# A change to a kernel

A Trainium2 kernel in Tile for eight cores. Each change is traced through the code before it is run; then its result is given, and at the end why.

## The inputs

From the reference program:

~~~python
D_MODEL = 1024
BATCH = 1
SEQ = 512
DEPTH = 1
ATTN_HEADS = 8
ATTN_HEAD_DIM = 64
ATTN_WIDTH = ATTN_HEADS * ATTN_HEAD_DIM
GMLP_GROUPS = 8
GMLP_GROUP_DIM = 64
GMLP_WIDTH = GMLP_GROUPS * GMLP_GROUP_DIM
MIX_WIDTH = ATTN_WIDTH + GMLP_WIDTH
IN_COLS = 3 * ATTN_WIDTH + 2 * GMLP_WIDTH
Q_BLOCK = 128
GMLP_CHUNK = 128
PEER_HEADS = 8
PEER_N_KEYS = 128
PEER_N_EXPERTS = PEER_N_KEYS * PEER_N_KEYS
PEER_QUERY_DIM = 256
PEER_HALF = PEER_QUERY_DIM // 2
PEER_TOPK = 16
PEER_TOKEN_BLOCK = 128
PLE_DIM = 256
LN_EPS = 1e-5
DEEPNORM_ALPHA = (2.0 * DEPTH) ** 0.25
DEEPNORM_BETA = (8.0 * DEPTH) ** -0.25
kernel_name = "hybrid_sb_attn_gmlp_peer_deepnorm"
_drawn_inputs = setup_float32
def setup_float32(seed: int = 0) -> dict:
    key = jax.random.key(0)
    ks = jax.random.split(key, 24)
    f32 = jnp.float32
    n = lambda k, shape, s: jax.random.normal(k, shape, f32) * s
    L = DEPTH
    return {
        "x": n(ks[0], (BATCH, SEQ, D_MODEL), 1.0),
        "p": n(ks[1], (DEPTH, BATCH, SEQ, PLE_DIM), 1.0),
        "w_in": n(ks[2], (L, D_MODEL, IN_COLS), D_MODEL ** -0.5),
        "attn_out_g": 1.0 + n(ks[3], (L, ATTN_WIDTH), 0.05),
        "gmlp_vn_g": 1.0 + n(ks[4], (L, GMLP_WIDTH), 0.05),
        "gmlp_vn_b": n(ks[5], (L, GMLP_WIDTH), 0.02),
        "gmlp_ws": n(ks[6], (L, GMLP_GROUPS, GMLP_CHUNK, GMLP_CHUNK), GMLP_CHUNK ** -0.5),
        "gmlp_bs": 1.0 + n(ks[7], (L, GMLP_GROUPS, GMLP_CHUNK), 0.1),
        "gmlp_out_g": 1.0 + n(ks[8], (L, GMLP_WIDTH), 0.05),
        "w_out": n(ks[9], (L, MIX_WIDTH, D_MODEL), MIX_WIDTH ** -0.5 * DEEPNORM_BETA),
        "ln1_g": 1.0 + n(ks[10], (L, D_MODEL), 0.05),
        "ln1_b": n(ks[11], (L, D_MODEL), 0.02),
        "peer_wq": n(ks[12], (L, D_MODEL, PEER_HEADS * PEER_QUERY_DIM), D_MODEL ** -0.5),
        "peer_subkeys": n(ks[13], (L, PEER_HEADS, 2, PEER_N_KEYS, PEER_HALF), PEER_HALF ** -0.5),
        "peer_u": n(ks[14], (L, PEER_N_EXPERTS, D_MODEL), D_MODEL ** -0.5),
        "peer_v": n(ks[15], (L, PEER_N_EXPERTS, D_MODEL), DEEPNORM_BETA),
        "ln2_g": 1.0 + n(ks[16], (L, D_MODEL), 0.05),
        "ln2_b": n(ks[17], (L, D_MODEL), 0.02),
        "ple_wproj": n(ks[18], (L, PLE_DIM, D_MODEL), PLE_DIM ** -0.5 * DEEPNORM_BETA),
        "ple_wgate": n(ks[19], (L, D_MODEL, D_MODEL), D_MODEL ** -0.5),
        "ple_bgate": n(ks[20], (L, D_MODEL), 0.02),
        "ln3_g": 1.0 + n(ks[21], (L, D_MODEL), 0.05),
        "ln3_b": n(ks[22], (L, D_MODEL), 0.02),
    }
def setup_float32(seed=0):
    import zlib
    import numpy as np
    out = dict(_drawn_inputs(seed))
    spreads = {}
    factors = {'gmlp_vn_b': 3.793, 'ln2_b': 2.969, 'ple_bgate': 29.207, 'ln3_b': 2.835}
    for name, (base, spread) in spreads.items():
        noise = np.random.default_rng([zlib.crc32(name.encode()), seed]).standard_normal(out[name].shape)
        drawn = base * np.exp(spread * noise) if base else spread * noise
        out[name] = __import__('jax').numpy.asarray(drawn.astype(out[name].dtype))
    for name, factor in factors.items():
        out[name] = (out[name] * factor).astype(out[name].dtype)
    return out
def setup_inputs():
    return {k: jnp.asarray(v).astype(jnp.bfloat16) for k, v in setup_float32(0).items()}
~~~

## The kernel

This version passes the check below. Parts that the changes do not touch are left out, as marked.

~~~python
from concourse import mybir
import concourse.bass as bass
BF = mybir.dt.bfloat16
F32 = mybir.dt.float32
F16 = mybir.dt.float16
I32 = mybir.dt.int32
ALU = mybir.AluOpType
ACT = mybir.ActivationFunctionType
RG = [list(range(8))]
CORES = ("core_a", "core_b", "hbm")
ALPHA = 2.0 ** 0.25
EPS = 1e-5
def input_shard_spec():
    return {
        "p": (None, None, CORES, None),
        "gmlp_vn_g": (None, CORES),
        "gmlp_vn_b": (None, CORES),
        "gmlp_ws": (None, CORES, None, None),
        "gmlp_bs": (None, CORES, None),
        "peer_wq": (None, None, CORES),
        "peer_subkeys": (None, CORES, None, None, None),
        "peer_u": (None, CORES, None),
        "peer_v": (None, CORES, None),
    }
def kernel(tc, ins, outs):
    nc = tc.nc
    out = outs[0]
    pid = nc.sync.partition_id()
    with tc.tile_pool(name="sb", bufs=1) as sb, tc.psum_pool(name="ps", bufs=1) as ps:
        with tc.manual_schedule():
            _body(tc, nc, ins, out, pid, sb, ps)
def _body(tc, nc, ins, out, pid, sb, ps):
    def T(shape, dt, name, **kw):
        return sb.tile(shape, dt, name=name, **kw)
    def P(shape, dt, name, tag, bufs):
        return ps.tile(shape, dt, name=name, tag=tag, bufs=bufs)
    def Z(shape, name, dt=F32):
        return P(shape, dt, name, "z", 4)
    def M(shape, name, dt=F32):
        return P(shape, dt, name, "m", 2)
    def TP(shape, name, dt=BF):
        return P(shape, dt, name, "tp", 2)
    dma = nc.sync.dma_start
    def power(o, i, e, n=1):
        nc.gpsimd.tensor_tensor(out=o, in0=i, in1=expo[e][:, 0:n], op=ALU.pow)
    def variance(nm, v, pst, eps=0.0):
        nc.vector.tensor_scalar(out=nm, in0=pst[:], scalar1=-1.0, scalar2=None, op0=ALU.mult)
        nc.vector.scalar_tensor_tensor(out=v, in0=pst[:, 0:1], scalar=nm[:, 0:1], in1=nm[:, 1:2], op0=ALU.mult, op1=ALU.subtract)
        if eps:
            nc.vector.tensor_scalar(out=v, in0=v, scalar1=eps, scalar2=None, op0=ALU.add)
    def moments(pst, pair, st, eps=True):
        if eps:
            nc.tensor.matmul(pst[:], onesf[:], epsr[:], start=True, stop=False)
        for i, t in enumerate(st):
            nc.tensor.matmul(pst[:], pair, t, start=not eps and i == 0, stop=i == len(st) - 1)
# ... lines 56 to 65 left out
    def load_x(tt):
        dma(out=xf[:, tt, :], in_=xs[tt * 128:tt * 128 + 128, :])
    def load_win(slot, seg):
        dma(out=win[:, :, slot, :], in_=w3[:, :, bass.ds(pid * 64 + seg * 512, 64)])
# ... lines 70 to 78 left out
    def load_wor(k, gs=(0, 1)):
        for g in gs:
            dma(out=wor[g * 64:g * 64 + 64, k:k + 2, :], in_=wo2[g, :, k:k + 2, :])
    def load_wor1(k, g):
        dma(out=wor[g * 64:g * 64 + 64, k, :], in_=wo2[g, :, k, :])
# ... lines 84 to 93 left out
    def load_u(lo, hi):
        for a in range(lo, hi):
            dma(out=un[a // 8][:, a % 8, :], in_=u3[:, a, :])
# ... lines 97 to 103 left out
    skn = T([128, 2, 128], BF, "skn", tag="skn")
    wqn = T([128, 8, 256], BF, "wqn", tag="oa1")
    def load_small():
        for dh in range(2):
            dma(out=x_nat[dh * 64:dh * 64 + 64, :], in_=xs[bass.ds(pid * 64, 64), dh * 512:dh * 512 + 512])
        dma(out=skn[:], in_=ins["peer_subkeys"][0, 0].rearrange("p n k -> n p k"))
    def load_wqn(k):
        wq3 = ins["peer_wq"][0].rearrange("(k p) c -> p k c", p=128)
        dma(out=wqn[:, k:k + 4, :], in_=wq3[:, k:k + 4, :])
    gdma = nc.gpsimd.dma_start
    rows = {}
    def load_rows(names):
        for nm, tag in names:
            r = T([128, 512], BF, "r_" + nm, tag=tag)
            for dh in range(2):
                dma(out=r[dh * 64:dh * 64 + 64, :], in_=ins[nm][0, dh * 512:dh * 512 + 512].partition_broadcast(64))
            rows[nm] = r
    def load_rows4(names):
        for nm, tag in names:
            r = T([128, 256], BF, "r_" + nm, tag=tag)
            for c in range(4):
                dma(out=r[c * 32:c * 32 + 32, :], in_=ins[nm][0, c * 256:c * 256 + 256].partition_broadcast(32))
            rows[nm] = r
# ... lines 127 to 146 left out
    onesf = T([1, 128], F32, "onesf")
    nc.gpsimd.memset(onesf[:], 1.0)
    epsr = T([1, 2], F32, "epsr")
# ... lines 150 to 161 left out
    for i, nm in enumerate(("ln1_g", "ln1_b", "ln2_g", "ln2_b")):
# ... lines 163 to 168 left out
        sl = slice(h * 64, h * 64 + 64)
# ... lines 170 to 177 left out
    with tc.collective(replica_groups=RG, shared_outs=[t[:] for t in [stall, mixg, mixa] + x1A + [keyr]], sems=7) as cc:
        sems = list(cc.sems)
        def send(dst, src, **kw):
            s = sems.pop(0)
            inc = cc.remote_dma_broadcast_einops(dst, src, remote_sem=s, **kw)
            return lambda: cc.wait_inc(s, inc, acquire=[dst])
        pw = M([128, 512], "pw")
        def warm_up(n):
            for _ in range(n):
                nc.tensor.matmul(pw[:], warm[:, 0:128], warm[:], start=True, stop=True)
        def dummy(n):
            pd = TP([128, 512], "pd", F32)
            for _ in range(n):
                nc.tensor.matmul(pd[:], idb[:], wor[:, 0, 0:512], start=True, stop=True)
        warm_up(5)
        xT = T([128, 8, 512], BF, "xT", tag="gr01")
# ... lines 194 to 204 left out
        def natural(tt):
            for k in range(8):
                nc.tensor.matmul(psV[tt // 2][:, tt % 2, :], xT[:, k, tt * 128:tt * 128 + 128], win[:, k, 3:5, :], start=k == 0, stop=k == 7)
# ... lines 208 to 219 left out
        def gelu_v(i):
            nc.scalar.activation(er[:, 2 * i:2 * i + 2], psV[i][:, :, 64:128], ACT.Erf, scale=0.5 ** 0.5)
            for c in (2 * i, 2 * i + 1):
                nc.vector.scalar_tensor_tensor(out=gv[:, c], in0=er[:, c], scalar=1.0, in1=psV[i][:, c % 2, 64:128], op0=ALU.add, op1=ALU.mult, accum_out=gst[:, c, 0:1])
        def gelu_sq(i):
            for c in (2 * i, 2 * i + 1):
                nc.scalar.activation(gsq[:, c], gv[:, c], ACT.Square, scale=512.0 ** -0.5, accum_out=gst[:, c, 1:2])
        def score(i):
            w = 128 * i + 128
            z = Z([128, w], f"z{i}")
            nc.tensor.matmul(z[:], qT[0:64, i * 128:w], kT[0:64, 0:w], start=True, stop=False, skip_group_check=True)
            nc.tensor.matmul(z[:, i * 128:w], idb[:], zneg[:], start=False, stop=True, skip_group_check=True)
            nc.scalar.activation(om[:, i, 0:w], z[:], ACT.Sigmoid, scale=-1.0)
        def score3():
            for j in (1, 0):
                z = Z([128, 256], f"z3{j}")
                sl = slice(j * 256, j * 256 + 256)
                nc.tensor.matmul(z[:], qT[0:64, 384:512], kT[0:64, sl], start=True, stop=j == 0, skip_group_check=True)
                if j == 1:
                    nc.tensor.matmul(z[:, 128:256], idb[:], zneg[:], start=False, stop=True, skip_group_check=True)
                nc.scalar.activation(om[:, 3, sl], z[:], ACT.Sigmoid, scale=-1.0)
        def scan3():
            for j in (1, 0):
                sl = slice(j * 256, j * 256 + 256)
                nc.vector.tensor_tensor_scan(out=Rb[:, 3, sl][:, ::-1], data0=om[:, 3, sl][:, ::-1], data1=warm[:, 0:256], initial=1.0 if j else Rb[:, 3, 256:257], op0=ALU.mult, op1=ALU.max)
        at_ = T([128, 4, 512], F16, "at_", tag="gr2")
        def scan(i):
            w = 128 * i + 128
            nc.vector.tensor_tensor_scan(out=Rb[:, i, 0:w][:, ::-1], data0=om[:, i, 0:w][:, ::-1], data1=warm[:, 0:w], initial=1.0, op0=ALU.mult, op1=ALU.max)
        def diff(i, eng):
            w = 128 * i + 128
            eng.tensor_tensor(out=at_[:, i, 0:w], in0=Rb[:, i, 1:w + 1], in1=Rb[:, i, 0:w], op=ALU.subtract)
        pws = TP([128, 128], "pws")
        nc.tensor.transpose(pws[:], wsn[:], idb[:])
        pgo = TP([128, 8], "pgo")
        nc.tensor.transpose(pgo[:], gbo[:], idb[0:8, 0:8])
        wT = T([128, 128], BF, "wT")
# ... lines 257 to 262 left out
        scan(0)
        diff(0, nc.gpsimd)
        scan(1)
        diff(1, nc.gpsimd)
        gelu_v(0)
        score(2)
        natural(2)
        natural(3)
        scan(2)
        diff(2, nc.gpsimd)
        gelu_sq(0)
        nc.scalar.copy(vh[:, 0:2], psV[0][:, :, 0:64])
        gelu_v(1)
        score3()
        gelu_sq(1)
        def warm_up2(n):
            pd = Z([128, 512], "pd3")
            for _ in range(n):
                nc.tensor.matmul(pd[:], idb[:], wor[:, 0, 0:512], start=True, stop=True)
        aT = T([128, 4, 512], F16, "aT", tag="gr3")
        def av(i):
            pa = TP([128, 4, 128], f"pa{i}", F16)
            for j in range(i + 1):
                nc.tensor.transpose(pa[:, j], at_[:, i, j * 128:j * 128 + 128], idh[:])
            nc.scalar.copy(aT[:, 0:i + 1, i * 128:i * 128 + 128], pa[:, 0:i + 1])
        def half(ap, u):
            return ap.rearrange("p (r u t) -> p u r t", u=2, t=32)[:, u]
        def av2(i):
            for j in range(i + 1):
                for u in range(2):
                    nc.tensor.matmul(psO[u * 64:u * 64 + 64, i * 64:i * 64 + 64], vh[:, j, :], half(aT[:, j, i * 128:i * 128 + 128], u), start=j == 0, stop=j == i, skip_group_check=True)
        mixO = T([128, 256], F16, "mixO", tag="mixO")
        av(0)
        av(1)
        nc.scalar.copy(vh[:, 2:4], psV[1][:, :, 0:64])
        nc.scalar.preload_act_table(ACT.Gelu)
        rstall = send(stall[:], gst[:].rearrange("p a b -> p (a b)"), repeat="R p f -> S p R f")
# ... lines 300 to 309 left out
        for k in range(8):
            for u in range(2):
                nc.tensor.matmul(psB[u * 64:u * 64 + 64, :], win[:, k, 2, :], half(xT[:, k, :], u), start=k == 0, stop=k == 7)
        psO = M([128, 256], "psO")
        av(2)
        psG = Z([128, 256], "psG")
        def spatial_bias():
            for u in range(2):
                nc.tensor.matmul(psG[u * 64:u * 64 + 64, :], ones1[:], half(bsr[:], u).unsqueeze(1).to_broadcast([1, 4, 2, 32]), start=True, stop=False, skip_group_check=True)
            for u in range(2):
                nc.tensor.matmul(psG[u * 64:u * 64 + 64, :], vnb[:], half(wT[:], u).unsqueeze(1).to_broadcast([128, 4, 2, 32]), start=False, stop=False, skip_group_check=True)
        spatial_bias()
        psk = Z([128, 2, 128], "psk", BF)
        for pp in range(2):
            nc.tensor.transpose(psk[:, pp, :], skn[:, pp, :], idb[:])
        skT = T([128, 2, 128], BF, "skT", tag="skT")
        wqT = T([128, 2, 8, 128], BF, "wqT", tag="oa0")
        pqs = [Z([128, 8, 128], f"pq{pp}", BF) for pp in range(2)]
        def key_proj(ks):
            for pp in range(2):
                for k in ks:
                    nc.tensor.transpose(pqs[pp][:, k, :], wqn[:, k, pp * 128:pp * 128 + 128], idb[:])
# ... lines 332 to 335 left out
        gtot = T([128, 4, 2], F32, "gtot")
        nc.vector.tensor_reduce(out=gtot[:].rearrange("p a b -> p (a b)"), in_=stall[:].rearrange("p r f -> p f r"), axis=mybir.AxisListType.X, op=ALU.add)
        gvar = T([128, 4], F32, "gvar")
        nc.vector.scalar_tensor_tensor(out=gvar[:], in0=gtot[:, :, 0], scalar=1.0 / 512 ** 2, in1=gtot[:, :, 0], op0=ALU.mult, op1=ALU.mult)
        nc.vector.scalar_tensor_tensor(out=gvar[:], in0=gtot[:, :, 1], scalar=4 * EPS, in1=gvar[:], op0=ALU.add, op1=ALU.subtract)
        gmv = T([128, 4, 1], F32, "gmv")
        nc.vector.tensor_scalar(out=gmv[:], in0=gtot[:, :, 0:1], scalar1=1.0 / 512, scalar2=None, op0=ALU.mult)
        grs = T([128, 4], F32, "grs")
        power(grs[:], gvar[:], -0.5, 4)
        ax = T([128, 512], F32, "ax", tag="tg")
        nc.gpsimd.tensor_scalar(out=ax[:], in0=x_nat[:], scalar1=ALPHA, scalar2=None, op0=ALU.mult)
        diff(3, nc.vector)
        av(3)
# ... lines 349 to 354 left out
        for c in range(4):
            nc.vector.scalar_tensor_tensor(out=vlh[:, c], in0=gv[:, c], scalar=gmv[:, c], in1=vng[:], op0=ALU.subtract, op1=ALU.mult)
        for c in range(4):
            nc.vector.tensor_scalar(out=wTc[:, c], in0=wT[:], scalar1=grs[:, c:c + 1], scalar2=None, op0=ALU.mult)
        for c in range(4):
            for u in range(2):
                nc.tensor.matmul(psG[u * 64:u * 64 + 64, c * 64:c * 64 + 64], vlh[:, c, :], half(wTc[:, c], u), start=False, stop=c == 3, skip_group_check=True)
        nc.scalar.copy(mixO[:], psO[:])
        rma = send(mixa[0:64], mixO[:], rearrange="R (i p) (S t) -> S p R (i t)", sizes={"i": 2})
        mixT = T([128, 256], F16, "mixT", tag="fs3")
        def ft_mm(a, pool=Z):
            pu = pool([128, 8, 128], f"pu{a}", BF)
            for k in range(8):
                nc.tensor.transpose(pu[:, k, :], un[a // 8][:, a % 8, k * 128:k * 128 + 128], idb[:])
            return pu
        def ft_ev(a, pu, eng):
            (nc.vector.tensor_copy if eng == 0 else nc.scalar.copy)(un[a // 8][:, a % 8, :], pu[:].rearrange("p k b -> p (k b)"))
        def ft(a, eng):
            ft_ev(a, ft_mm(a, M), eng)
        nc.vector.tensor_copy(skT[:], psk[:])
        nc.scalar.copy(wqT[:, 0], pqs[0][:])
        rma()
        mix = (mixa, mixg)
# ... lines 378 to 382 left out
        st1 = [T([128, 2], F32, f"st1{i}") for i in range(2)]
        cols = [slice(i * 256, i * 256 + 256) for i in range(2)]
        def gain(g, i):
            sl = slice(g * 64, g * 64 + 64)
            lo, n = ((0, 2), (2, 2), (4, 4))[i]
            s4 = slice(lo, lo + n)
            nc.vector.tensor_tensor(out=mixs[sl, s4], in0=mix[g][sl, s4], in1=goT[sl, s4].unsqueeze(2).to_broadcast([64, n, 64]), op=ALU.mult)
        def square(g):
            sl = slice(g * 64, g * 64 + 64)
            nc.scalar.activation(msq[sl], mix[g][sl], ACT.Square)
        def proj(g, s):
            sl = slice(g * 64, g * 64 + 64)
            for dh in range(2):
                nc.tensor.matmul(psP[g][dh * 64:dh * 64 + 64, :], mixs[sl, s, :], wor[sl, s, dh * 512:dh * 512 + 512], start=s == 0, stop=s == 7)
        psS = Z([128, 2], "psS")
        def mean_sq():
            for dh in range(2):
                for s in range(8):
                    nc.tensor.matmul(psS[dh * 64:dh * 64 + 64, :], msq[:, s, :], oneselb[:], start=s == 0, stop=s == 7)
            nc.vector.tensor_scalar(out=rms[:], in0=psS[:], scalar1=EPS, scalar2=None, op0=ALU.add)
            power(rms[:], rms[:], -0.5, 2)
        nc.vector.tensor_mul(mixT[:], gu[:], psG[:])
        nc.vector.tensor_copy(wqT[:, 1], pqs[1][:])
# ... lines 406 to 410 left out
        rmg = send(mixg[64:128], mixT[:], rearrange="R (i p) (S t) -> S p R (i t)", sizes={"i": 2})
        pus = {a: ft_mm(a, TP) for a in range(2)}
        pgb = Z([128, 32], "pgb", BF)
        nc.tensor.transpose(pgb[:], gb[:], idb[0:32, 0:32])
# ... lines 415 to 432 left out
        for cl in cols:
            nc.vector.scalar_tensor_tensor(out=ax[:, cl], in0=psP[0][:, cl], scalar=rms[:, 0:1], in1=ax[:, cl], op0=ALU.mult, op1=ALU.add)
        for st, cl in zip(st1, cols):
            nc.vector.scalar_tensor_tensor(out=y1[:, cl], in0=psP[1][:, cl], scalar=rms[:, 1:2], in1=ax[:, cl], op0=ALU.mult, op1=ALU.add, accum_out=st[:, 0:1])
        wp = T([128, 8, 256], F16, "wp", tag="ga", bufs=2)
        pwps = []
        for k2 in range(4):
            pwp = Z([128, 2, 256], "pwp")
            for kk in range(2):
                for pp in range(2):
                    nc.tensor.matmul(pwp[:, kk, pp * 128:pp * 128 + 128], wqT[:, pp, k2 * 2 + kk, :], skT[:, pp, :], start=True, stop=True)
            pwps.append(pwp)
        def wp_ev(k2, eng):
            (nc.vector.tensor_copy if eng == 0 else nc.scalar.copy)(wp[:, k2 * 2:k2 * 2 + 2, :], pwps[k2][:])
        wp_ev(0, 1)
        sq = T([128, 512], BF, "sq", tag="sq")
        for st, cl in zip(st1, cols):
            nc.scalar.activation(sq[:, cl], y1[:, cl], ACT.Square, accum_out=st[:, 1:2])
        wp_ev(1, 0)
        for a in (2, 3):
            pus[a] = ft_mm(a, TP)
        pst = M([128, 2], "pst1", F32)
        moments(pst, pairm[:], [st[:] for st in st1])
        nm1 = T([128, 2], F32, "nm1")
        nvar1 = T([128, 1], F32, "nvar1")
        variance(nm1[:], nvar1[:], pst)
        rs1 = T([128, 1], F32, "rs1")
        power(rs1[:], nvar1[:], -0.5)
        ft_ev(2, pus[2], 1)
        wp_ev(2, 1)
# ... lines 463 to 467 left out
        for i in range(2):
            nc.vector.tensor_scalar(out=z1[:, i * 256:i * 256 + 256], in0=y1[:, i * 256:i * 256 + 256], scalar1=nm1[:, 0:1], scalar2=rs1[:], op0=ALU.add, op1=ALU.mult)
        ptx = [pool([128, 2, 64], f"ptx{c}", F16) for c, pool in enumerate((TP, TP, M, M))]
        for c in range(4):
            nc.tensor.transpose(ptx[c][:], z1[:, c * 128:c * 128 + 128], idh[:])
        x1T = [T([128, n, 64], F16, f"x1T{i}", tag=f"xxT{(2, 1, 0)[i]}") for i, n in enumerate((2, 2, 4))]
        rx = []
        def xk(k):
            dh, c = k // 4, k % 4
            return (c, dh) if c < 2 else (2, 2 * dh + c - 2)
        for i, chunk in enumerate(((0,), (1,), (2, 3))):
            for dh in range(2):
                for c in chunk:
# ... lines 481 to 483 left out
                    if c % 2 == 0:
                        nc.vector.tensor_scalar(out=dst, in0=ptx[c][:, dh], scalar1=g, scalar2=b, op0=ALU.mult, op1=ALU.add)
                    else:
                        nc.scalar.activation(dst, ptx[c][:, dh], ACT.Identity, bias=b, scale=g)
            rx.append(send(x1A[i][:], x1T[i][:], repeat="R p c t -> S p R c t"))
        KORD = (0, 4, 1, 5, 2, 3, 6, 7)
        for a, pool in ((7, Z), (8, TP), (9, TP), (10, M), (11, M)):
            pus[a] = ft_mm(a, pool)
        for a, eng in ((4, 0), (5, 1), (6, 0), (7, 0), (8, 0), (9, 1), (10, 0), (11, 1)):
            ft_ev(a, pus[a], eng)
        for w in rx:
            w()
        nc.gpsimd.iota(iorep[:], [[1, 128], [0, 16]], base=0, channel_multiplier=0, allow_small_or_imprecise_dtypes=True)
        dma(out=junk[0:1], in_=x1A[2][0:1, 0, 0, 0:8])
        load_u(12, 16)
        load_rows((("ln1_g", "rg"), ("ln1_b", "rb")))
        x1n = T([128, 512], F32, "x1n", tag="yy2")
        nc.gpsimd.tensor_tensor(out=x1n[:], in0=z1[:], in1=rows["ln1_g"][:], op=ALU.mult)
        nc.gpsimd.tensor_tensor(out=x1n[:], in0=x1n[:], in1=rows["ln1_b"][:], op=ALU.add)
        vw = [T([128, 8, 1024], BF, f"vw{i}", tag=f"vw{i}") for i in range(2)]
        for a in range(16):
            dma(out=vw[a // 8][:, a % 8, :], in_=v3[:, a, :])
        gh = T([128, 16, 8, 64], F16, "gh", tag="gh")
        def hstep(a):
            ph = Z([128, 512], "ph")
            for k in KORD:
                i, sl = xk(k)
                nc.tensor.matmul(ph[:], un[a // 8][:, a % 8, k * 128:k * 128 + 128], x1A[i][:, :, sl, :], start=k == 0, stop=k == 7)
            nc.scalar.activation(gh[:, a].rearrange("p r t -> p (r t)"), ph[:], ACT.Gelu)
        psc = [Z([128, 256], f"psc{i}") for i in range(4)]
        for k, tt in [(k, tt) for lo, hi in ((0, 2), (2, 4), (4, 8)) for tt in range(4) for k in KORD[lo:hi]]:
                i, sl = xk(k)
                for u in range(2):
                    nc.tensor.matmul(psc[tt][u * 64:u * 64 + 64, :], x1A[i][:, 2 * tt + u, sl, :], wp[:, k, :], start=k == 0, stop=k == 7)
        pk = T([128, 4, 2, 128], F32, "pk", tag="ob0")
        top = T([128, 4, 2, 16], F32, "top")
# ... lines 520 to 535 left out
        nc.vector.tensor_scalar(out=ia[:], in0=ti[:, :, 0, :], scalar1=127, scalar2=7, op0=ALU.bitwise_and, op1=ALU.logical_shift_left)
        nc.vector.tensor_scalar(out=ib[:], in0=ti[:, :, 1, :], scalar1=127, scalar2=None, op0=ALU.bitwise_and)
        mx = T([128, 4], F32, "mx")
        nc.vector.tensor_add(mx[:], top[:, :, 0, 0], top[:, :, 1, 0])
# ... lines 540 to 542 left out
        NC_ = 54
# ... lines 544 to 546 left out
        for i0, ni, nj in groups:
            for dst, s1, s2, op in ((cand, v1[:], top[:, :, 1, :], ALU.add), (code, ia[:], ib[:], ALU.bitwise_or)):
                nc.vector.tensor_tensor(
                    out=dst[:, :, o:o + ni * nj].rearrange("p h (i j) -> p h i j", i=ni),
# ... lines 551 to 560 left out
        def top16(dst, src, imm):
            tmp = T([128, 4, NC_], F32, "c2", tag="fs2")
            for p0 in (0, 2):
                for tt in (p0, p0 + 1):
                    nc.vector.max(out=dst[:, tt, 0:8], in_=src[:, tt])
                for tt in (p0, p0 + 1):
                    nc.vector.match_replace(out=tmp[:, tt], in_to_replace=dst[:, tt, 0:8], in_values=src[:, tt], imm_value=imm)
                for tt in (p0, p0 + 1):
                    nc.vector.max(out=dst[:, tt, 8:16], in_=tmp[:, tt])
# ... lines 570 to 581 left out
        nc.vector.tensor_scalar(out=abi[:, :, 0, :], in0=ki, scalar1=16383, scalar2=7, op0=ALU.bitwise_and, op1=ALU.logical_shift_right)
        nc.vector.tensor_scalar(out=abi[:, :, 1, :], in0=ki, scalar1=127, scalar2=None, op0=ALU.bitwise_and)
        graw = T([128, 4, 16], F32, "graw")
        nc.vector.tensor_scalar(out=graw[:].bitcast(I32), in0=ki, scalar1=-16384, scalar2=None, op0=ALU.bitwise_and)
        gz = T([128, 4], F32, "gz")
        nc.vector.tensor_reduce(out=gz[:], in_=graw[:], axis=mybir.AxisListType.X, op=ALU.add)
        nc.vector.reciprocal(gz[:], gz[:])
        keys = T([64, 4, 2, 3, 16], F16, "keys")
        for u in range(2):
            sl = slice(u * 64, u * 64 + 64)
            nc.vector.tensor_copy(keys[:, :, u, 0:2, :], abi[sl])
            nc.vector.tensor_mul(keys[:, :, u, 2, :], graw[sl], gz[sl].unsqueeze(2).to_broadcast([64, 4, 16]))
        rkey = send(keyr[:], keys[:].rearrange("p u w v k -> p (u w) (v k)"), rearrange="R q S f -> S q R f")
        rkey()
# ... lines 596 to 612 left out
    with tc.collective(replica_groups=RG, shared_outs=[Gr01[:], Gr[2], Gr[3], Frt[:], Ort[:], csb[0][:], csb[1][:]], sems=21) as cc:
        sems = list(cc.sems)
        kv = T([64, 3, 8, 16], F16, "kv", tag="kv")
        nc.vector.tensor_copy(kv[:], keyr[:].rearrange("p r (v k) -> p v r k", v=3))
        pkt = TP([128, 3, 64], "pkt", F16)
        for v in range(3):
            nc.tensor.transpose(pkt[:, v, :], kv[:, v].rearrange("p r k -> p (r k)"), idh[0:64, 0:64])
# ... lines 620 to 622 left out
        hstep(8)
        box = {}
        def cs1():
            gbp = T([128, 8, 2], F16, "gbp")
            for v in range(2):
                nc.vector.tensor_copy(gbp[:, :, v], gbT[:, 16 + 8 * v:24 + 8 * v])
            e2 = T([1, 2], BF, "e2")
            nc.vector.memset(e2[:, 0:1], 0.0)
            nc.vector.memset(e2[:, 1:2], 1.0)
            pcs = TP([128, 2], "pcs", F32)
            for k in range(8):
                nc.tensor.matmul(pcs[:], wgs[:, k, :], gbp[:, k, :], start=k == 0, stop=False)
            nc.tensor.matmul(pcs[:], bgr[:], e2[:], start=False, stop=True)
            csl = T([128, 2], F16, "csl")
            nc.scalar.mul(csl[:, 0:1], pcs[:, 0:1], 1.0 / 1024)
            nc.scalar.copy(csl[:, 1:2], pcs[:, 1:2])
            box["csl"] = csl
        def cs2():
            csl = box["csl"]
            pct = TP([1, 2, 128], "pct", F16)
            for v in range(2):
                nc.tensor.transpose(pct[:, v], csl[:, v:v + 1], idh[:])
            csr = T([1, 2, 128], F16, "csr")
            nc.scalar.copy(csr[:], pct[:])
            rcs = [send2(cc, sems, csb[v][:], csr[:, v], repeat="R p f -> S p R f") for v in range(2)]
            box["rcs"] = rcs
        rG = []
        nc.gpsimd.memset(selm[:], 0.0)
        nc.gpsimd.memset(redm[:], 0.0)
        pair4 = T([128, 128], F32, "pair4", tag="pairm")
        def selm_fill():
            for u in range(2):
                nc.vector.tensor_reduce(out=redm[:, u, u * 16:u * 16 + 16], in_=idb[:].rearrange("p (r q) -> p q r", r=8), axis=mybir.AxisListType.X, op=ALU.max)
            for c in range(4):
                sl = slice(c * 32, c * 32 + 32)
                nc.vector.tensor_scalar(out=pair4[sl, :].rearrange("p (c t) -> p c t", c=4), in0=idb[sl, sl].unsqueeze(1).to_broadcast([32, 4, 32]), scalar1=1.0 / 1024, scalar2=None, op0=ALU.mult)
            for nm in ("ln2_g", "ln2_b"):
                nc.vector.tensor_scalar(out=rows[nm][:], in0=rows[nm][:], scalar1=ALPHA, scalar2=None, op0=ALU.mult)
            for h in range(2):
                for c2 in range(2):
                    nc.vector.tensor_copy(selm[:, h, c2, :].rearrange("p (d c t) -> p d c t", d=2, c=2)[:, :, c2, :], idb[:].rearrange("p (d h t) -> p d h t", d=2, h=2)[:, :, h, :])
        x1h = T([128, 512], F16, "x1h", tag="zz")
        wpj = T([128, 2, 1024], BF, "wpj", tag="iorep")
        def make_at(tt, cuts, at=None):
            if at is None:
                rG[tt]()
                at = T([128, 16, 8, 16], F16, "at", tag="ga", bufs=2)
            grv = Gr[tt].rearrange("p r a t -> p a r t")
            for lo, hi in zip(cuts[:-1], cuts[1:]):
                nc.vector.tensor_tensor(out=at[:, lo:hi], in0=gh[:, lo:hi, :, tt * 16:tt * 16 + 16], in1=grv[:, lo:hi], op=ALU.mult)
            return at
        for tt in range(4):
            oa = T([128, 128, 16], F16, "oa", tag=f"oa{tt % 2}")
            ob = T([128, 128, 16], F16, "ob", tag=f"ob{tt % 2}")
            def bc(v):
                return kT3[:, v, tt * 16:tt * 16 + 16].unsqueeze(1).to_broadcast([128, 128, 16])
            nc.vector.tensor_tensor(out=oa[:], in0=iorep[:], in1=bc(0), op=ALU.is_equal)
            nc.vector.tensor_tensor(out=ob[:], in0=iorep[:], in1=bc(1), op=ALU.is_equal)
            nc.vector.tensor_tensor(out=oa[:], in0=oa[:], in1=bc(2), op=ALU.mult)
            gs = T([128, 8, 16, 16], F16, "gs", tag="ga", bufs=2)
            for q in range(4):
                pg = (TP if q % 2 == 0 else M)([128, 4, 128], "pg", F32)
                for t in range(4):
                    nc.tensor.matmul(pg[:, t, :], ob[:, :, q * 4 + t], oa[:, :, q * 4 + t], start=True, stop=True)
                nc.scalar.copy(gs[:].rearrange("p s a t -> p (s a) t")[:, :, q * 4:q * 4 + 4], pg[:].rearrange("p t a -> p a t"))
            rG.append(send2(cc, sems, Gr[tt], gs[:], rearrange="R p S a t -> S p R a t"))
            if tt == 3:
# ... lines 690 to 697 left out
        dma(out=wpj[:], in_=ins["ple_wproj"][0].rearrange("(k p) c -> p k c", p=128))
        make_at(0, (12, 15, 16), at0)
        rF = []
        def v_step(tt, at, hooks):
            last = tt == 3
            pf0 = Z([128, 512], "pf0")
            if last:
                pf1 = [Z([128, 256], f"pf1{i}") for i in range(2)]
            else:
                pf1 = [Z([128, 512], "pf1")]
            n1 = len(pf1)
            w1 = 512 // n1
            fs = T([128, 2, 512], F16, "fs", tag=f"fs{tt % 2}")
            def mm0(a):
                nc.tensor.matmul(pf0[:], at[:, a].rearrange("p r t -> p (r t)"), vw[a // 8][:, a % 8, 0:512], start=a == 0, stop=a == 15)
            def mm1(a):
                for i in range(n1):
                    nc.tensor.matmul(pf1[i][:], at[:, a].rearrange("p r t -> p (r t)"), vw[a // 8][:, a % 8, 512 + i * w1:512 + i * w1 + w1], start=a == 0, stop=a == 15)
            if last:
                for a in range(16):
                    mm0(a)
                    if a % 2 == 0 and a // 2 in hooks:
                        hooks[a // 2]()
                nc.scalar.copy(fs[:, 0], pf0[:])
                rF.append(send2(cc, sems, Frt[:, tt, 0:512], fs[:, 0], rearrange="R (S q) f -> S (R q) f"))
                for i in range(2):
                    for a in range(16):
                        nc.tensor.matmul(pf1[i][:], at[:, a].rearrange("p r t -> p (r t)"), vw[a // 8][:, a % 8, 512 + i * w1:512 + i * w1 + w1], start=a == 0, stop=a == 15)
                    nc.vector.tensor_copy(fs[:, 1, i * w1:i * w1 + w1], pf1[i][:])
                    rF.append(send2(cc, sems, Frt[:, tt, 512 + i * w1:512 + i * w1 + w1], fs[:, 1, i * w1:i * w1 + w1], rearrange="R (S q) f -> S (R q) f"))
            else:
                for a in range(16):
                    mm0(a)
                    mm1(a)
                    if a in hooks:
                        hooks[a]()
                nc.vector.tensor_copy(fs[:, 0], pf0[:])
                nc.scalar.copy(fs[:, 1], pf1[0][:])
                rF.append(send2(cc, sems, Frt[:, tt], fs[:].rearrange("p d f -> p (d f)"), rearrange="R (S q) f -> S (R q) f"))
        def wproj1():
            ppT = TP([128, 2, 64], "ppT")
            for k in range(2):
                nc.tensor.transpose(ppT[:, k, :], pn[:, k * 128:k * 128 + 128], idb[0:64, 0:64])
            pT = T([128, 2, 64], BF, "pT")
            nc.vector.tensor_copy(pT[:], ppT[:])
            return pT
        def gate_rows():
            for w in box["rcs"]:
                w()
            box["cm"] = T([128, 1024], F16, "cm", tag="oa0")
            rowd = nc.dram_tensor("gate_rows", [2, 1024], F16, kind="Internal")
            for v in range(2):
                dma(out=rowd[v:v + 1, :], in_=csb[v][:].rearrange("p r f -> p (r f)"))
            dma(out=box["cm"][:], in_=rowd[0, :].partition_broadcast(128))
            box["gbias"] = T([128, 256], F16, "gbias", tag="tg")
            for c in range(4):
                dma(out=box["gbias"][c * 32:c * 32 + 32, :], in_=rowd[1, c * 256:c * 256 + 256].partition_broadcast(32))
        pph = T([128, 2, 256], F16, "pph", tag="sq")
        def wproj2(pT, h):
            pps = M([128, 256], "pps")
            for k in range(2):
                for c in range(4):
                    nc.tensor.matmul(pps[c * 32:c * 32 + 32, :], pT[:, k, h * 32:h * 32 + 32], wpj[:, k, c * 256:c * 256 + 256], start=k == 0, stop=k == 1, tile_position=(0, c * 32))
            nc.scalar.mul(pph[:, h], pps[:], 0.5)
        class Tail:
            pass
        def t0(h):
            o = Tail()
            o.pr = M([128, 256], "pr")
            for c2 in range(2):
                nc.tensor.matmul(o.pr[:], selm[:, h, c2, :], x1h[:, c2 * 256:c2 * 256 + 256], start=c2 == 0, stop=False, skip_group_check=True)
            rF[2 * h]()
            add_f(o, h, 0, range(4), False)
            return o
        def add_f(o, h, u, cs, stop):
            for c in cs:
                nc.tensor.matmul(o.pr[c * 32:c * 32 + 32, :], redm[:, u, :], Frt[:, 2 * h + u, c * 256:c * 256 + 256], start=False, stop=stop, tile_position=(0, c * 32), skip_group_check=True)
        def t12(o):
            h = 1
            o.st = T([128, 2], F32, "stt1")
            o.y = T([128, 256], F16, "y21", tag="kv")
            o.xT = T([128, 2, 4, 32], F16, "x2T1", tag="xxT1")
            o.pgt = M([128, 256], "pgt")
            sq = T([128, 256], BF, "sqt", tag="skn")
            pts = {}
            def evac(sl):
                nc.vector.tensor_scalar(out=o.y[sl], in0=o.pr[sl], scalar1=1.0, scalar2=0.0, op0=ALU.mult, op1=ALU.add, accum_out=o.st[sl, 0:1])
                nc.scalar.activation(sq[sl], o.y[sl], ACT.Square, accum_out=o.st[sl, 1:2])
            def trans(c0, c1):
                sl = slice(c0 * 32, c1 * 32)
                pt = TP([128, 2, c1 - c0, 32], "ptt", F16)
                for cc_ in range(2):
                    nc.tensor.transpose(pt[:, cc_].rearrange("p c t -> p (c t)"), o.y[sl, cc_ * 128:cc_ * 128 + 128], idh[sl, sl])
                (nc.vector.tensor_copy if c0 == 0 else nc.scalar.copy)(o.xT[:, :, c0:c1, :], pt[:])
            def gate(ks):
                for k in ks:
                    for c in range(4):
                        nc.tensor.matmul(o.pgt[c * 32:c * 32 + 32, :], o.xT[:, k % 2, k // 2, :], wgf[:, k, c * 256:c * 256 + 256], start=k == 0, stop=k == 7, tile_position=(0, c * 32), skip_group_check=True)
            rF[3]()
            add_f(o, h, 1, range(2), True)
            rF[4]()
            add_f(o, h, 1, range(2, 3), True)
            evac(slice(0, 96))
            trans(0, 3)
            rF[5]()
            add_f(o, h, 1, range(3, 4), True)
            evac(slice(96, 128))
            gate(range(0, 4))
            stats(o, "1a")
            power(o.rs[:], o.nv[:], -0.5)
            trans(3, 4)
            gate(range(4, 8))
            wproj2(box["p"], 1)
            keep_warm(4)
        def t1(h, o):
            rF[2 * h + 1]()
            add_f(o, h, 1, range(4), True)
            o.st = T([128, 2], F32, f"stt{h}")
            o.y = T([128, 256], F16, f"y2{h}", tag=("mixO", "kv")[h])
            nc.vector.tensor_scalar(out=o.y[:], in0=o.pr[:], scalar1=1.0, scalar2=0.0, op0=ALU.mult, op1=ALU.add, accum_out=o.st[:, 0:1])
            sq = T([128, 256], BF, "sqt", tag="skn")
            nc.scalar.activation(sq[:], o.y[:], ACT.Square, accum_out=o.st[:, 1:2])
        def stats(o, nm):
            pst = TP([128, 2], "pstt", F32)
            moments(pst, pair4[:], [o.st[:]], nm[0] == "1")
            o.nm = T([128, 2], F32, f"nm{nm}")
            o.nv = T([128, 1], F32, f"nv{nm}")
            o.rs = T([128, 1], F32, f"rs{nm}")
            variance(o.nm[:], o.nv[:], pst, 0.0 if nm[0] == "1" else EPS)
        def t2(h, o):
            pt = TP([128, 2, 4, 32], "ptt", F16)
            for cc_ in range(2):
                nc.tensor.transpose(pt[:, cc_].rearrange("p c t -> p (c t)"), o.y[:, cc_ * 128:cc_ * 128 + 128], idh[:])
            o.xT = T([128, 2, 4, 32], F16, f"x2T{h}", tag=f"xxT{h}")
            nc.vector.tensor_copy(o.xT[:], pt[:])
        def t2s(h, o):
            stats(o, f"{h}a")
            power(o.rs[:], o.nv[:], -0.5)
        def t2b(h, o):
            o.pgt = M([128, 256], "pgt")
            for k in range(8):
                for c in range(4):
                    nc.tensor.matmul(o.pgt[c * 32:c * 32 + 32, :], o.xT[:, k % 2, k // 2, :], wgf[:, k, c * 256:c * 256 + 256], start=k == 0, stop=k == 7, tile_position=(0, c * 32), skip_group_check=True)
        def t3(h, o):
            o.z = T([128, 256], F32, f"z2{h}", tag=("e0", "e1")[h])
            nc.vector.scalar_tensor_tensor(out=o.z[:], in0=o.y[:], scalar=o.nm[:, 0:1], in1=rows["ln2_g"][:], op0=ALU.add, op1=ALU.mult)
            tg = T([128, 256], F32, f"tgt{h}", tag="x_nat")
            nc.vector.scalar_tensor_tensor(out=tg[:], in0=o.pgt[:], scalar=o.rs[:], in1=box["gbias"][:], op0=ALU.mult, op1=ALU.add)
            nc.scalar.activation(tg[:], tg[:], ACT.Tanh, scale=0.5)
            if h == 1:
                nc.scalar.preload_act_table_set("natural_log_exp_and_others")
            nc.vector.scalar_tensor_tensor(out=o.z[:], in0=o.z[:], scalar=o.rs[:], in1=rows["ln2_b"][:], op0=ALU.mult, op1=ALU.add)
            nc.vector.scalar_tensor_tensor(out=tg[:], in0=tg[:], scalar=1.0, in1=pph[:, h, :], op0=ALU.add, op1=ALU.mult)
            o.y3 = T([128, 256], F32, f"y3{h}", tag=("fs2", "fs3")[h])
            nc.vector.scalar_tensor_tensor(out=o.y3[:], in0=o.z[:], scalar=1.0, in1=tg[:], op0=ALU.mult, op1=ALU.add, accum_out=o.st[:, 0:1])
            nc.vector.scalar_tensor_tensor(out=o.z[:], in0=o.y3[:], scalar=1.0, in1=o.y3[:], op0=ALU.mult, op1=ALU.mult, accum_out=o.st[:, 1:2])
        def t4(h, o):
            stats(o, f"{h}b")
            if h == 0:
                power(o.rs[:], o.nv[:], -0.5)
            else:
                nc.scalar.activation(o.rs[:], o.nv[:], ACT.Ln)
                nc.scalar.activation(o.rs[:], o.rs[:], ACT.Exp, scale=-0.5)
            nc.vector.scalar_tensor_tensor(out=o.y3[:], in0=o.y3[:], scalar=o.nm[:, 0:1], in1=rows["ln3_g"][:], op0=ALU.add, op1=ALU.mult)
            ob_ = T([128, 256], BF, f"obt{h}", tag=("vlh", "skT")[h])
            nc.vector.scalar_tensor_tensor(out=ob_[:], in0=o.y3[:], scalar=o.rs[:], in1=rows["ln3_b"][:], op0=ALU.mult, op1=ALU.add)
            ov = out[0].rearrange("(r h t) (c f) -> h c t r f", r=8, h=2, c=4)
            n = 2 + 2 * h
            w = 128 // n
            rO = [send2(cc, sems, Ort[i * w:i * w + w, h], ob_[i * w:i * w + w], repeat="R p f -> S p R f") for i in range(n)]
            for i in range(n):
                rO[i]()
                for c in range(4 * i // n, 4 * (i + 1) // n):
                    dma(out=ov[h, c], in_=Ort[c * 32:c * 32 + 32, h])
        wgf = wgt[:].rearrange("p k c -> p (k c)").bitcast(F16).rearrange("p (k c) -> p k c", k=8)
        def fold_gate(k0):
            for k in range(k0, k0 + 4):
                nc.vector.scalar_tensor_tensor(out=wgf[:, k, :], in0=wgt[:, k, :], scalar=gbT[:, 16 + k:17 + k], in1=box["cm"][:], op0=ALU.mult, op1=ALU.subtract)
        nxt = {}
        nc.scalar.preload_act_table(ACT.Tanh)
        for tt in range(4):
            if tt < 3:
                nxt[tt + 1] = make_at(tt + 1, (0, 8, 16))
            hooks = {}
            if tt == 0:
                selm_fill()
                hooks[0] = gate_rows
                hooks[12] = lambda: fold_gate(0)
            if tt == 1:
                hooks[2] = lambda: box.__setitem__("p", wproj1())
                hooks[3] = lambda: fold_gate(4)
                hooks[8] = lambda: wproj2(box["p"], 0)
                hooks[12] = lambda: box.__setitem__("t", t0(0))
            if tt == 2:
                hooks[4] = lambda: t1(0, box["t"])
                hooks[7] = lambda: t2(0, box["t"])
                hooks[8] = lambda: t2s(0, box["t"])
                hooks[10] = lambda: t2b(0, box["t"])
                hooks[13] = lambda: t3(0, box["t"])
            if tt == 3:
                hooks[2] = lambda: t4(0, box["t"])
            v_step(tt, at0 if tt == 0 else nxt[tt], hooks)
        def keep_warm(n):
            pd = Z([128, 512], "pd2")
            for _ in range(n):
                nc.tensor.matmul(pd[:], idb[:], vw[0][:, 0, 0:512], start=True, stop=True)
        o = t0(1)
        t12(o)
        t3(1, o)
        t4(1, o)
def send2(cc, sems, dst, src, **kw):
    s = sems.pop(0)
    inc = cc.remote_dma_broadcast_einops(dst, src, remote_sem=s, **kw)
    return lambda: cc.wait_inc(s, inc, acquire=[dst])
~~~

## The check

Each version is built for the chip and then run in the instruction-level simulator with its race detector on. The run must end, and the outputs must be finite and agree with the reference within bounds. A version can fail by a data race, a semaphore race, a deadlock, NaN or inf, wrong values, a read of memory that it has not written, or a refusal by the build. The simulator fills memory that was never written with NaN and refuses most reads of bytes that still belong to an earlier tile. Tile gives a tile its slot at its first write; tiles of one tag take their slots in the order in which the code first writes them, while other ready work may be reordered; a deadlock over slots is found when the kernel is built.

## Change 1, to the kernel above

~~~diff
--- before.py
+++ after.py
@@ -722,6 +722,8 @@
                 rF.append(send2(cc, sems, Frt[:, tt, 0:512], fs[:, 0], rearrange="R (S q) f -> S (R q) f"))
                 for i in range(2):
                     for a in range(16):
+                        if (i, a) in hooks:
+                            hooks[i, a]()
                         nc.tensor.matmul(pf1[i][:], at[:, a].rearrange("p r t -> p (r t)"), vw[a // 8][:, a % 8, 512 + i * w1:512 + i * w1 + w1], start=a == 0, stop=a == 15)
                     nc.vector.tensor_copy(fs[:, 1, i * w1:i * w1 + w1], pf1[i][:])
                     rF.append(send2(cc, sems, Frt[:, tt, 512 + i * w1:512 + i * w1 + w1], fs[:, 1, i * w1:i * w1 + w1], rearrange="R (S q) f -> S (R q) f"))
@@ -772,43 +774,50 @@
         def add_f(o, h, u, cs, stop):
             for c in cs:
                 nc.tensor.matmul(o.pr[c * 32:c * 32 + 32, :], redm[:, u, :], Frt[:, 2 * h + u, c * 256:c * 256 + 256], start=False, stop=stop, tile_position=(0, c * 32), skip_group_check=True)
-        def t12(o):
-            h = 1
+        def t12a(o):
             o.st = T([128, 2], F32, "stt1")
             o.y = T([128, 256], F16, "y21", tag="kv")
+            o.sq = T([128, 256], BF, "sqt", tag="skn")
+            rF[3]()
+            add_f(o, 1, 1, range(2), True)
+            rF[4]()
+            add_f(o, 1, 1, range(2, 3), True)
+            evac(o, slice(0, 96))
+        def evac(o, sl):
+            nc.vector.tensor_scalar(out=o.y[sl], in0=o.pr[sl], scalar1=1.0, scalar2=0.0, op0=ALU.mult, op1=ALU.add, accum_out=o.st[sl, 0:1])
+            nc.scalar.activation(o.sq[sl], o.pr[sl], ACT.Square, accum_out=o.st[sl, 1:2])
+        def t12(o):
             o.xT = T([128, 2, 4, 32], F16, "x2T1", tag="xxT1")
             o.pgt = M([128, 256], "pgt")
-            sq = T([128, 256], BF, "sqt", tag="skn")
-            pts = {}
-            def evac(sl):
-                nc.vector.tensor_scalar(out=o.y[sl], in0=o.pr[sl], scalar1=1.0, scalar2=0.0, op0=ALU.mult, op1=ALU.add, accum_out=o.st[sl, 0:1])
-                nc.scalar.activation(sq[sl], o.y[sl], ACT.Square, accum_out=o.st[sl, 1:2])
             def trans(c0, c1):
                 sl = slice(c0 * 32, c1 * 32)
                 pt = TP([128, 2, c1 - c0, 32], "ptt", F16)
                 for cc_ in range(2):
                     nc.tensor.transpose(pt[:, cc_].rearrange("p c t -> p (c t)"), o.y[sl, cc_ * 128:cc_ * 128 + 128], idh[sl, sl])
-                (nc.vector.tensor_copy if c0 == 0 else nc.scalar.copy)(o.xT[:, :, c0:c1, :], pt[:])
+                nc.scalar.copy(o.xT[:, :, c0:c1, :], pt[:])
             def gate(ks):
                 for k in ks:
                     for c in range(4):
                         nc.tensor.matmul(o.pgt[c * 32:c * 32 + 32, :], o.xT[:, k % 2, k // 2, :], wgf[:, k, c * 256:c * 256 + 256], start=k == 0, stop=k == 7, tile_position=(0, c * 32), skip_group_check=True)
-            rF[3]()
-            add_f(o, h, 1, range(2), True)
-            rF[4]()
-            add_f(o, h, 1, range(2, 3), True)
-            evac(slice(0, 96))
             trans(0, 3)
+            gate(range(6))
             rF[5]()
-            add_f(o, h, 1, range(3, 4), True)
-            evac(slice(96, 128))
-            gate(range(0, 4))
-            stats(o, "1a")
-            power(o.rs[:], o.nv[:], -0.5)
+            add_f(o, 1, 1, range(3, 4), True)
+            evac(o, slice(96, 128))
             trans(3, 4)
-            gate(range(4, 8))
+            negvar(o, "1a")
+            nc.gpsimd.tensor_scalar(out=o.rs[:], in0=o.nv[:], scalar1=-1.0, scalar2=-0.5, op0=ALU.mult, op1=ALU.pow)
+            gate(range(6, 8))
             wproj2(box["p"], 1)
             keep_warm(4)
+        def negvar(o, nm):
+            pst = TP([128, 2], "pstt", F32)
+            moments(pst, pair4[:], [o.st[:]])
+            o.nm = T([128, 1], F32, f"nm{nm}")
+            o.nv = T([128, 1], F32, f"nv{nm}")
+            o.rs = T([128, 1], F32, f"rs{nm}")
+            nc.vector.scalar_tensor_tensor(out=o.nv[:], in0=pst[:, 0:1], scalar=pst[:, 0:1], in1=pst[:, 1:2], op0=ALU.mult, op1=ALU.subtract)
+            nc.vector.tensor_scalar(out=o.nm[:], in0=pst[:, 0:1], scalar1=-1.0, scalar2=None, op0=ALU.mult)
         def t1(h, o):
             rF[2 * h + 1]()
             add_f(o, h, 1, range(4), True)
@@ -852,11 +861,12 @@
             nc.vector.scalar_tensor_tensor(out=o.y3[:], in0=o.z[:], scalar=1.0, in1=tg[:], op0=ALU.mult, op1=ALU.add, accum_out=o.st[:, 0:1])
             nc.vector.scalar_tensor_tensor(out=o.z[:], in0=o.y3[:], scalar=1.0, in1=o.y3[:], op0=ALU.mult, op1=ALU.mult, accum_out=o.st[:, 1:2])
         def t4(h, o):
-            stats(o, f"{h}b")
             if h == 0:
+                stats(o, "0b")
                 power(o.rs[:], o.nv[:], -0.5)
             else:
-                nc.scalar.activation(o.rs[:], o.nv[:], ACT.Ln)
+                negvar(o, "1b")
+                nc.scalar.activation(o.rs[:], o.nv[:], ACT.Ln, scale=-1.0)
                 nc.scalar.activation(o.rs[:], o.rs[:], ACT.Exp, scale=-0.5)
             nc.vector.scalar_tensor_tensor(out=o.y3[:], in0=o.y3[:], scalar=o.nm[:, 0:1], in1=rows["ln3_g"][:], op0=ALU.add, op1=ALU.mult)
             ob_ = T([128, 256], BF, f"obt{h}", tag=("vlh", "skT")[h])
@@ -896,12 +906,14 @@
                 hooks[13] = lambda: t3(0, box["t"])
             if tt == 3:
                 hooks[2] = lambda: t4(0, box["t"])
+                hooks[0, 8] = lambda: box.__setitem__("t1", t0(1))
+                hooks[1, 13] = lambda: t12a(box["t1"])
             v_step(tt, at0 if tt == 0 else nxt[tt], hooks)
         def keep_warm(n):
             pd = Z([128, 512], "pd2")
             for _ in range(n):
                 nc.tensor.matmul(pd[:], idb[:], vw[0][:, 0, 0:512], start=True, stop=True)
-        o = t0(1)
+        o = box["t1"]
         t12(o)
         t3(1, o)
         t4(1, o)
~~~

### Trace

1. Hunks in diff order:
 - `v_step`, last branch: each trip of the `pf1` loops looks up `(i, a)` in `hooks`.
 - `t12` is split. `t12a` writes `o.st`, `o.y` (tag kv) and `o.sq` (tag skn), waits on `rF[3]` and `rF[4]`, and reads `Frt[:, 3]`. `evac` now squares `o.pr` (PSUM, tag m) instead of `o.y`. The `trans` copies all go to ScalarE. `gate` is cut 6+2 instead of 4+4. `rs` comes from a GpSimd `tensor_scalar` with mult and pow.
 - New `negvar`: `pst` (tag tp), `nm` [128,1], `nv`, `rs`.
 - `t4(1)` uses `negvar` and `Ln` with scale -1.
 - Hooks `(0, 8)` and `(1, 13)` at tt 3 run `t0(1)` and `t12a`. `o` then comes from `box["t1"]`.

2. Hook keys. At tt 3 the dict holds 2, (0,8) and (1,13). The first loop tests `a % 2 == 0 and a // 2 in hooks`, so only a=4 matches, with key 2. In the new loops trip (0,0) finds nothing, (0,8) runs `t0(1)`, (1,13) runs `t12a`, and (1,15) finds nothing. Earlier tt values use integer keys only. Each hook fires once.

3. Does a hook index `rF` before its entry exists? After tt 0 to 2 the list holds indices 0, 1 and 2. At tt 3, index 3 is appended before the `pf1` loops, index 4 after i=0 and index 5 after i=1. `t0(1)` calls `rF[2]`, which exists. `t12a` at (1,13) calls 3 and 4, and both exist. `rF[5]` is called in `t12`, after `v_step`. The indices close.

4. Can the earlier waits deadlock across cores? `t12a` needs every core's sends 3 and 4. Each is issued after that core's `pf0` or `pf1[0]` copy, before (1,13) in program order. The earlier `t0(1)` needs send 2, issued at the end of tt 2. No send among these depends on `t12a`, so no cycle arises. Semaphores are still popped in the order of `send2` calls, and no hook between them adds a send: `t0` and `t12a` contain none, and `t4(0)` keeps its place. All cores run the same order.

5. Data coverage of `Frt`. Send 3 fills columns 0:512 and `add_f` with c=0,1 reads 0:512. Send 4 fills 512:768 and c=2 reads that. Send 5 fills 768:1024 and c=3 reads it in `t12`. Each read follows its wait.

6. PSUM slots. Tag m has two. Before `t0(1)` its users are `pr` of h=0 (last read by `t1(0)` at tt 2) and `pgt` of h=0 (last read by `t3(0)`, a=13 of tt 2). At (0,8) `pr` of h=1 can take a slot, and `pgt` of h=1 takes the other. `pps` in `wproj2` is the third tile and needs `pr` released; both `evac` calls precede it. Tag z at tt 3 holds `pf0`, two `pf1` and one more, four in all; `pd2` comes later. Tag tp sees `ptt`, `ptt`, `pstt` in turn, each evacuated in order. The slots close.

7. Does starting `pr` inside the open `pf1` group clear its bits? The Trainium skill's PSUM page confines the clear to the output's 2 KiB bank and written quadrants. Tile pads each PSUM tile to a bank, so `pr` and `pf1[0]` are in different banks. The open sum survives.

8. `evac` now has VectorE and ScalarE both read `o.pr[sl]`, and TensorE later writes partitions 96 to 127 of that bank. Simultaneous accesses in one bank and quadrant would collide, but Tile serializes any two engines on one bank of a tensor. That closes it. `Square` of the unrounded fp32 sum differs from the squared fp16 `y` only by rounding.

9. `gate(range(6))` before `trans(3, 4)`: k=0,1 read `xT[:, k%2, 0]`, k=2,3 read index 1, and k=4,5 read index 2. `trans(0, 3)` writes indices 0 to 2. k=6,7 read index 3, written by `trans(3, 4)` ahead of them. The accumulation still starts at k=0 and stops at k=7.

10. SBUF tags: kv and skn are now first written by this half at (1,13). Their earlier tiles, `kv` and the h=0 `sqt`, had their last uses in the routing part and in `t1(0)`. The names `o.st`, `o.y` and `o.sq` are on the same object passed to `t12`. `keep_warm` is defined before `t12` runs. `t3` and `t4` use only `nm[:, 0:1]`, so [128,1] suffices.

11. Signs. `moments` defaults to eps=True, as the old "1a" and "1b" calls did, so `pst[:, 1]` is E2 plus the eps term. `negvar` is meant to give mean² − (E2+eps) = −(var+eps). The GpSimd instruction multiplies by −1 and raises to −0.5; its operands `nv` and `rs` are in SBUF, legal for that engine. `Ln` with scale −1 also sees the positive variance. The algebra is right. The Trainium skill does not say whether this `tensor_scalar` form of pow is allowed there.

12. Operands of the new VectorE instruction: `scalar_tensor_tensor(out=o.nv[:], in0=pst[:, 0:1], scalar=pst[:, 0:1], in1=pst[:, 1:2], ...)`. `pst` is `TP([128, 2], ...)`, a PSUM tile. `in0` and `in1` are both tensor inputs, and both lie in PSUM. The Trainium skill's PSUM page allows a VectorE instruction at most one tensor input from PSUM; the pointer scalar does not count. Given two, the chip reads the second as zeros.
 The old `variance` kept within this: it first wrote `nm` to SBUF from `pst[:]`, then used `in0=pst[:, 0:1]` with `in1=nm[:, 1:2]`. The new code drops that staging of column 1, and its `nm` copy now follows and covers only column 0. No line closes this.

13. What follows if nothing refuses it and zeros are read? `nv` = mean² − 0 ≥ 0, so −nv ≤ 0. Raised to −0.5 it gives NaN or inf, and `Ln` of it is bad as well. If the simulator reads both columns as written, the values are right. Both `negvar` calls, "1a" and "1b", carry the same operand pair.

14. Weighing. Hooks, waits, banks, tags, gate order and algebra all close. The one open breach is the pair of PSUM tensor inputs in `negvar`. It is fixed when the code is traced, on every schedule, so an operand check in the build would meet it before any run. Failing such a check, NaN is the next candidate. The forecast is a refusal at build, with some room for a builder and simulator that let the pair through.

Verdict before the run: the build refuses it (chance of passing: 27 in 100).

### Result

The version was refused by the build.

~~~text
AssertionError: tensor_scalar on nc.gpsimd: op0=mult and op1=pow must each be one of bypass, add, subtract, mult, max, min, is_equal, is_gt, is_ge, is_le, is_lt, the Pool engine's TENSOR_SCALAR op set (neuron-cc: NCC_IXCG966 "Instruction engine check failed (Pool)"; a bit-vector op pair is a Vector-engine-only form there, NCC_IBIR766). not_equal and the bit-vector ops run on nc.vector.tensor_scalar; divide, pow, mod and abs_max on neither engine's tensor_scalar
~~~

## Trying a fix

The message refuses a `tensor_scalar` on nc.gpsimd with op0=mult and op1=pow, since `pow` is outside the Pool engine's TENSOR_SCALAR op set. That is the line in `t12` which the change wrote to form `o.rs` as (-1 * `o.nv`) to the power -0.5. Step 11 left its legality open. A repair has to negate with mult alone and raise through the kernel's `power`, a GpSimd `tensor_tensor`, which the unchanged version already runs in place on `rms`. The message names no PSUM operand, but `negvar`, used for "1a" and "1b", still passes `pst` as both `in0` and `in1`, two PSUM tensor inputs where one is allowed. Staging both negated columns in `o.nm` first gives (-mean) * (-mean) + (-(E2 + eps)), the same negative variance, from SBUF.

~~~diff
--- before.py
+++ after.py
@@ -807,5 +807,6 @@
             trans(3, 4)
             negvar(o, "1a")
-            nc.gpsimd.tensor_scalar(out=o.rs[:], in0=o.nv[:], scalar1=-1.0, scalar2=-0.5, op0=ALU.mult, op1=ALU.pow)
+            nc.gpsimd.tensor_scalar(out=o.rs[:], in0=o.nv[:], scalar1=-1.0, scalar2=None, op0=ALU.mult)
+            power(o.rs[:], o.rs[:], -0.5)
             gate(range(6, 8))
             wproj2(box["p"], 1)
@@ -814,9 +815,9 @@
             pst = TP([128, 2], "pstt", F32)
             moments(pst, pair4[:], [o.st[:]])
-            o.nm = T([128, 1], F32, f"nm{nm}")
+            o.nm = T([128, 2], F32, f"nm{nm}")
             o.nv = T([128, 1], F32, f"nv{nm}")
             o.rs = T([128, 1], F32, f"rs{nm}")
-            nc.vector.scalar_tensor_tensor(out=o.nv[:], in0=pst[:, 0:1], scalar=pst[:, 0:1], in1=pst[:, 1:2], op0=ALU.mult, op1=ALU.subtract)
-            nc.vector.tensor_scalar(out=o.nm[:], in0=pst[:, 0:1], scalar1=-1.0, scalar2=None, op0=ALU.mult)
+            nc.vector.tensor_scalar(out=o.nm[:], in0=pst[:], scalar1=-1.0, scalar2=None, op0=ALU.mult)
+            nc.vector.scalar_tensor_tensor(out=o.nv[:], in0=o.nm[:, 0:1], scalar=o.nm[:, 0:1], in1=o.nm[:, 1:2], op0=ALU.mult, op1=ALU.add)
         def t1(h, o):
             rF[2 * h + 1]()
~~~

Pool now runs only a mult `tensor_scalar` and the `tensor_tensor` pow, both forms used elsewhere in the kernel, and `negvar` reads PSUM through one input. `o.nm` returns to the two columns that `stats` gave it, so no space is added over the passing version. `Ln` with scale -1 still sees a negative `nv`. The remaining risk is a fault hidden by the refusal, in the early hooks or the slots of tag m; the recount finds none. Chance of passing: 84 in 100.

The patched version passed the check.

The run confirms that the build accepts the split into mult and `power` and that the outputs agree; the patched version was not run on a chip. The patch cures the fault. It gives up the fused negate-and-power instruction and the direct reads of `pst` for `nv`. The `negvar` hunks, which also serve "1b", were not tested alone, so the run does not prove that they were needed. The try says that a repair "has to negate with mult alone"; that is too strict, since a positive variance, as `variance` forms it, would let `power` take the root with no negation.

## Why change 1 failed

The deciding rule comes from the build: a GpSimd `tensor_scalar` takes only ops of that instruction's own set, and `pow` is outside it. The instruction form decides, since the same engine runs `pow` in a `tensor_tensor`.

Before the change, `variance` gave `t12` a positive variance, so `power` could take its root with no sign flip. The sign chosen in `negvar` is what called for a multiplication ahead of the root.

On a chip. The build refuses this version, so no program exists and nothing reaches a chip.

The trace in hindsight. The forecast of a build refusal was right, but by a wrong cause: step 12 blamed the two PSUM tensor inputs in `negvar`, which the message does not mention.

Step 11 reached the guilty line and left the legality of `pow` open. Step 14 then said "The one open breach is the pair of PSUM tensor inputs", which is false: step 11's question was open too, and it decided the case.

Step 6 said "`pf0`, two `pf1` and one more, four in all"; the tt 3 step creates three z tiles, and `pd2` comes afterwards.

`negvar(o, "1a")` is called before the refused line, so the builder likely let the PSUM pair through at its call. What the pair would give was not run, as the patched version does not have it. That version leaves the lines of steps 2 to 9 as they are; in step 10, `nm` is [128,2] again.

To carry over. When a change puts a `tensor_scalar` on GpSimd, with one op or two, check each op against the set that this instruction accepts on that engine; `pow` passing in `tensor_tensor` there does not carry over.
